# A change to a kernel

A Trainium2 kernel in raw Bass. Each change is traced through the code before it is run; then its result is given, and at the end why.

## The inputs

From the reference program:

~~~python
D_MODEL = 2048
BATCH = 1
SEQ = 256
DEPTH = 2
GRID_W = 64
CTX_LEN = 256
N_MIXERS = 2
N_HEADS = 16
N_KV_HEADS = 4
HEAD_DIM = D_MODEL // N_HEADS
KV_GROUP = N_HEADS // N_KV_HEADS
KV_DIM = N_KV_HEADS * HEAD_DIM
QKV_DIM = D_MODEL + 2 * KV_DIM
ROPE_THETA = 10000.0
Q_BLOCK = 128
N_FOURIER_GROUPS = 8
FOURIER_GROUP_DIM = D_MODEL // N_FOURIER_GROUPS
D_FF = 4 * D_MODEL
N_MOD = 6
EPS = 1e-6
N_ATTN_LAYERS = (DEPTH + N_MIXERS - 1) // N_MIXERS
N_FOURIER_LAYERS = DEPTH // N_MIXERS
kernel_name = "hybrid_gqa_fourier_dit_block"
_drawn_inputs = setup_inputs
def setup_inputs(seed: int = 0) -> dict:
    key = jax.random.key(seed)
    ks = jax.random.split(key, 16)
    f32 = jnp.float32
    def normal(k, shape, std):
        return jax.random.normal(k, shape, f32) * std
    return {
        "x": normal(ks[0], (BATCH, SEQ, D_MODEL), 1.0),
        "c": normal(ks[1], (BATCH, D_MODEL), 1.0),
        "ctx": normal(ks[2], (BATCH, CTX_LEN, D_MODEL), 1.0),
        "c_ctx": normal(ks[3], (D_MODEL,), 1.0),
        "ada_w": normal(ks[4], (DEPTH, D_MODEL, N_MOD * D_MODEL), 0.02),
        "ada_b": normal(ks[5], (DEPTH, N_MOD * D_MODEL), 0.05),
        "norm_mix_g": 1.0 + normal(ks[6], (DEPTH, D_MODEL), 0.02),
        "norm_mlp_g": 1.0 + normal(ks[7], (DEPTH, D_MODEL), 0.02),
        "attn_w_qkv": normal(ks[8], (N_ATTN_LAYERS, D_MODEL, QKV_DIM), D_MODEL ** -0.5),
        "attn_q_norm_g": 1.0 + normal(ks[9], (N_ATTN_LAYERS, HEAD_DIM), 0.02),
        "attn_k_norm_g": 1.0 + normal(ks[10], (N_ATTN_LAYERS, HEAD_DIM), 0.02),
        "attn_w_o": normal(ks[11], (N_ATTN_LAYERS, D_MODEL, D_MODEL), D_MODEL ** -0.5),
        "fourier_w_o": normal(ks[12], (N_FOURIER_LAYERS, D_MODEL, D_MODEL), D_MODEL ** -0.5),
        "mlp_w1": normal(ks[13], (DEPTH, D_MODEL, D_FF), D_MODEL ** -0.5),
        "mlp_w2": normal(ks[14], (DEPTH, D_FF, D_MODEL), D_FF ** -0.5),
        "final_norm_g": 1.0 + normal(ks[15], (D_MODEL,), 0.02),
    }
def setup_inputs(seed=0):
    import zlib
    import numpy as np
    out = dict(_drawn_inputs(seed))
    spreads = {}
    factors = {'norm_mix_g': 8.0,
     'norm_mlp_g': 2.786,
     'attn_q_norm_g': 8.0,
     'attn_k_norm_g': 8.0,
     'final_norm_g': 2.774}
    for name, (base, spread) in spreads.items():
        noise = np.random.default_rng([zlib.crc32(name.encode()), seed]).standard_normal(out[name].shape)
        drawn = base * np.exp(spread * noise) if base else spread * noise
        out[name] = __import__('jax').numpy.asarray(drawn.astype(out[name].dtype))
    for name, factor in factors.items():
        out[name] = (out[name] * factor).astype(out[name].dtype)
    return out
~~~

## The kernel

This version passes the check below. Parts that the changes do not touch are left out, as marked.

~~~python
from contextlib import ExitStack
import numpy as np
import concourse.bass as bass
from concourse import mybir
F32 = mybir.dt.float32
F32R = mybir.dt.float32r
ALU = mybir.AluOpType
ACT = mybir.ActivationFunctionType
AX_X = mybir.AxisListType.X
P = 128
D = 2048
KT = D // P
T = 256
HEADS, KV_HEADS, HD = 16, 4, 128
D_FF = 8192
FT = D_FF // P
GRID_W = 64
EPS = 1e-6
ROOT_D = float(D) ** 0.5
ROOT_HD = float(HD) ** 0.5
SCALE = float(HD) ** -0.5
NC = 1024
# ... lines 23 to 35 stand in the diff
N_MISC = 114
def layer_block(nc, x, c, ctx_in, c_ctx, ada_w, ada_b, norm_mix_g, norm_mlp_g, w_qkv, q_g, k_g, w_o,
                fourier_w, w1, w2, final_g, ident_in, swap_in, rope_in, dft_in, out):
    stack = ExitStack()
    base = [(nc.sbuf_base + 31) // 32 * 32]
    def place(name, shape, dt, at):
        return nc.alloc_sbuf_tensor_at(name, shape, dt, offset=at)
    def sb(name, shape, dt=F32):
        at = base[0]
        base[0] += (int(np.prod(shape[1:])) * 4 + 31) // 32 * 32
        return place(name, shape, dt, at)
    xT = sb("xT", [P, KT, T])
    h_hi = sb("h_hi", [P, KT, T], F32R)
    h_lo = sb("h_lo", [P, KT, T], F32R)
    shared = base[0]
    base[0] += 65536
    raw = sb("raw", [P, RAW, 2, NC])
# ... lines 53 to 58 stand in the diff
    swap = sb("swap", [P, P])
    bias_col = sb("bias_col", [P, 192])
    mod_col = sb("mod_col", [P, 192])
# ... lines 62 to 67 stand in the diff
    rstd = sb("rstd", [P, 2, T])
    assert base[0] <= nc.sbuf_usable_end, base[0]
    x_rows = place("x_rows", [P, 2, D], F32, shared)
# ... lines 71 to 76 stand in the diff
    hc_lo = place("hc_lo", [P, KT, T], F32R, shared + 16384)
    qT = place("qT", [P, HEADS, T], F32, shared)
    prob = place("prob", [P, 3, 2 * T], F32, shared + 16384)
    probT = place("probT", [P, 2, 4, T], F32, shared + 22528)
    kT = place("kT", [P, KV_HEADS, 2 * T], F32, shared + 32768)
    vS = place("vS", [P, 4, KV_HEADS * HD], F32, shared + 40960)
    hsq = place("hsq", [P, 2, 2 * T], F32, shared + 49152)
# ... lines 84 to 95 left out
    ps = stack.enter_context(nc.psum_tensor("ps", [P, 8, 512], F32))
    def sem(name):
        return stack.enter_context(nc.semaphore(name))
    raw_in = [sem(f"raw_in{i}") for i in range(RAW)]
    ada_in = [sem(f"ada_in{i}") for i in range(2)]
    small_in = sem("small_in")
    x_in = sem("x_in")
# ... lines 103 to 114 stand in the diff
    sig_ready = sem("sig_ready")
    silu_ready = sem("silu_ready")
    start_mods = sem("start_mods")
    a_ready = sem("a_ready")
    rows_T = sem("rows_T")
    rows_out = sem("rows_out")
    sq_ready = sem("sq_ready")
    sq_used = sem("sq_used")
# ... lines 123 to 131 left out
    v_out = sem("v_out")
# ... lines 133 to 138 left out
    head_ready = sem("head_ready")
# ... lines 140 to 171 left out
    w2_v = [w2[l].rearrange("(g q k p) n -> g q p k n", p=P, k=2, q=4) for l in range(2)]
    ada_v = [ada_w[l].rearrange("(t p) (m n) -> m t p n", p=P, n=D) for l in range(2)]
    block = stack.enter_context(nc.Block())
# ... lines 175 to 192 stand in the diff
            for q in range(8):
                load_piece(P_Q + 8 * b + q, wqkv_v[q, :, :, b * NC:(b + 1) * NC])
        for l in range(2):
            for b in range(2):
                for q in range(8):
                    load_piece(P_WO[l] + 8 * b + q, wo_v[l][q, :, :, b * NC:(b + 1) * NC])
            with sp.Fori(0, 4) as it:
# ... lines 200 to 206 left out
        sp.wait_ge(out_done, 32)
    @block.gpsimd
    def _(pool):
        def load_ada(n, src):
            if n >= 2:
                pool.wait_ge(ada_used, n - 1)
            pool.dma_start(ada_raw[:, n % 2, :], src).then_inc(ada_in[n % 2], 16)
        def load_ada_in_loop(n, src, it, stride, ticks):
            pool.wait_ge(ticked, it * stride + ticks)
            pool.wait_ge(ada_used, it * stride + (n - 1))
            nc.gpsimd.tensor_tensor(tick[:, 0:1], tick[:, 1:2], tick[:, 1:2], ALU.add).then_inc(ticked, 1)
            pool.dma_start(ada_raw[:, n % 2, :], src).then_inc(ada_in[n % 2], 16)
# ... lines 219 to 225 left out
        for s in range(2):
            lay, m = SUMS[7 + s]
            with pool.Fori(0, 8) as g:
                src = ada_w[lay, :, m * D:(m + 1) * D].rearrange("(g a p) n -> g a p n", a=2, p=P)
                for a in range(2):
                    load_ada_in_loop(16 * (7 + s) + a, src[g, a], g, 2, 64 + 16 * s + a + 1)
        for t in range(KT):
            load_ada(16 * 9 + t, ada_v[1][SUMS[9][1], t])
    @block.scalar
    def _(act):
# ... lines 236 to 246 stand in the diff
            act.wait_ge(held, held_before)
            act.wait_ge(wait_sem, value)
            act.activation(sig[:, 0:1], sig[:, 1:2], ACT.Copy).then_inc(held, 1)
        def split_block(first, hook=None, it=None, stride=0, pieces=8):
            for p in range(pieces):
                if hook:
                    hook(p)
                for s in (first + 2 * p + LOOKAHEAD, first + 2 * p + 1 + LOOKAHEAD):
                    if it is not None or s < LAST_SLICE:
                        split_hi(s, it, stride)
        def square_pair(n, i, src):
            if 8 * n + i >= 2:
                act.wait_ge(sq_used, 8 * n + i - 1)
            act.activation(sq[:, i % 2], src[:, 2 * i:2 * i + 2, :], ACT.Square).then_inc(sq_ready, 1)
# ... lines 261 to 263 left out
        def modulate(n, i, shift, dst):
# ... lines 265 to 270 left out
            act.activation(dst[:, 2 * i:2 * i + 2, :], tn[:, i % 2], ACT.Copy).then_inc(hhi_ready, 1)
        act.wait_ge(ticked, 1)
        act.activation(tick[:, 2:3], tick[:, 1:2], ACT.Copy).then_inc(held, 1)
        act.activation(tick[:, 3:4], tick[:, 1:2], ACT.Copy).then_inc(u_ready, 1)
        act.dma_start(vec_rows[0:96, 0, :], ada_b[0].rearrange("(t p) -> t p", p=P)).then_inc(small_in, 16)
        act.dma_start(vec_rows[0:96, 1, :], ada_b[1].rearrange("(t p) -> t p", p=P)).then_inc(small_in, 16)
        for r, n, v in ((V_C, 16, c[0]), (V_CC, 16, c_ctx), (V_FIN, 16, final_g), (V_QG, 1, q_g[0]), (V_KG, 1, k_g[0])):
            act.dma_start(vec_rows[r:r + n, 2, :], v.rearrange("(t p) -> t p", p=P)).then_inc(small_in, 16)
        act.dma_start(vec_rows[V_MIX:V_MIX + 32, 2, :], norm_mix_g.rearrange("l (t p) -> (l t) p", p=P)).then_inc(small_in, 16)
        act.dma_start(vec_rows[V_MLP:V_MLP + 32, 2, :], norm_mlp_g.rearrange("l (t p) -> (l t) p", p=P)).then_inc(small_in, 16)
        act.dma_start(ident[:, :], ident_in).then_inc(small_in, 16)
        act.dma_start(swap[:, :], swap_in).then_inc(small_in, 16)
        act.dma_start(rope[:, :, :], rope_in.rearrange("a p t -> p a t")).then_inc(small_in, 16)
        act.dma_start(x_rows[:, :, :], x[0].rearrange("(a p) d -> p a d", p=P)).then_inc(x_in, 16)
# ... lines 285 to 298 stand in the diff
                act.wait_ge(t_ready, c0 + 1)
                for k in range(2):
                    kt = 2 * i + k
                    act.activation(tn[:, n, k], tn[:, n, k], ACT.Identity, bias=shift[:, kt:kt + 1],
                                   scale=a_col[:, n, kt:kt + 1]).then_inc(mod_done, 1)
                act.wait_ge(mod_done, 2 * (c0 + 1))
                act.activation(dst[:, 2 * i:2 * i + 2, :], tn[:, n], ACT.Copy).then_inc(hhi_ready, 1)
# ... lines 306 to 308 left out
        act.wait_ge(slice_done, 2 * P_Q)
        for g in range(KV_HEADS):
            act.activation(kT[:, g, :], ps[:, g, :], ACT.Copy).then_inc(k_out, 1)
# ... lines 312 to 327 left out
        for b in range(2):
            act.wait_ge(slice_done, 2 * P_Q + 16 * (b + 1))
            for i in range(4):
                act.activation(qT[:, 8 * b + 2 * i:8 * b + 2 * i + 2, :].rearrange("p a t -> p (a t)"),
                               ps[:, 4 * b + i, :], ACT.Copy).then_inc(q_out, 1)
# ... lines 333 to 337 left out
        for n in range(37):
# ... lines 339 to 345 left out
            if 0 <= m < 32:
# ... lines 347 to 350 left out
                act.activation(probT[:, h % 2, :, qt * P:(qt + 1) * P],
                               ps[:, 3 + m % 2, :].rearrange("p (s q) -> p s q", s=4), ACT.Copy).then_inc(probT_out, 1)
            if n >= 5 and n % 2 == 1:
                h = (n - 5) // 2
                act.wait_ge(pv_ready, h + 1)
                act.activation(h_hi[:, h, :], ps[:, 5 + h % 2, 0:T], ACT.Copy).then_inc(o_hi_ready, 1)
        for l in range(2):
            n = 2 + 2 * l
            if l == 1:
                act.wait_ge(slice_done, 2 * P_WO[1])
# ... lines 361 to 367 left out
                act.activation(dft_hi[:, :, :], dft[:, :, :], ACT.Copy).then_inc(dft_hi_ready, 1)
# ... lines 369 to 371 left out
                for g in range(9):
                    if g < 8:
                        for nt in range(2):
# ... lines 375 to 377 left out
                            act.activation(z_hi[:, g % 2, nt, :], ps[:, 2 * (g % 2) + nt, :], ACT.Copy).then_inc(zhi_ready, 1)
                    if g + 2 < 8:
                        modulate(3, g + 2, mod_col[:, 96:112], h_hi)
                    if g >= 1:
                        act.wait_ge(y_mm, g)
                        act.activation(h_hi[:, 2 * g - 2:2 * g, :].rearrange("p a t -> p (a t)"), ps[:, 4 + (g - 1) % 2, :],
                                       ACT.Copy, scale=1.0 / T).then_inc(yhi_ready, 1)
# ... lines 385 to 393 left out
            def relu_square(blk, it=None):
                b = blk % 2
                count = 32 * l + 4 * blk
                if it is None:
                    act.wait_ge(slice_done, 2 * P_UP[l] + 16 * (blk + 1))
                    f0 = 8 * blk
                    rows = u[:, f0:f0 + 8, :]
                else:
                    hold(slice_done, it * 32 + (2 * P_UP[l] + 16 * (blk + 1)), it * 4 + (12 * l - 3 + 2 * b))
                    rows = u[:, bass.ds(it * 16 + 8 * blk, 8), :]
# ... lines 404 to 410 left out
                act.activation(rows, rows, ACT.Square).then_inc(u_ready, 1)
# ... lines 412 to 419 left out
            def u_hi(s, i, g=None):
                slot = i % 4
                if g is None:
                    src = u[:, 2 * i:2 * i + 2, :]
                else:
                    src = u[:, bass.ds(g * 8 + 2 * i, 2), :]
                act.activation(h_hi[:, 2 * slot:2 * slot + 2, :], src, ACT.Copy).then_inc(uhi_ready, 1)
            for s in range(2):
                first = 2 * P_DOWN[l] + 64 * s
                if s == 0:
                    act.wait_ge(slice_done, first)
# ... lines 431 to 458 left out
        for tt in range(2):
            act.wait_ge(fin_out, 4 * tt + 4)
            act.dma_start(out[0, tt * P:(tt + 1) * P, :], y_rows[:, tt, :]).then_inc(out_done, 16)
    @block.vector
    def _(dve):
        def split_lo(s, it=None, stride=0):
            if it is None:
                dve.wait_ge(hi_ready, s + 1)
            else:
                dve.wait_ge(hi_ready, it * stride + (s + 1))
            nc.vector.tensor_tensor(w_lo[:, s % SPLIT, :], raw[:, s // 2 % RAW, s % 2, :],
                                    w_hi[:, s % SPLIT, :].bitcast(F32), ALU.subtract).then_inc(lo_ready, 1)
        def ada_step(n, first, t, it=None, stride=0):
# ... lines 472 to 475 left out
            else:
                dve.wait_ge(ada_in[n % 2], it * (8 * stride) + 16 * (n // 2 + 1))
                dve.wait_ge(ada_used, it * stride + n)
            if isinstance(t, int):
                col = silu[:, t, 0:1]
            else:
                col = silu[:, bass.ds(t, 1), 0:1].rearrange("p a b -> p (a b)")
            if first:
                ins = nc.vector.tensor_scalar(ada_sum[:, :], ada_raw[:, n % 2, :], col, None, ALU.mult)
            else:
# ... lines 486 to 499 stand in the diff
                                           ALU.mult).then_inc(dve_step, 1)
            steps[0] += 1
            dve.wait_ge(dve_step, steps[0])
# ... lines 503 to 506 left out
        def step(ins):
            ins.then_inc(dve_step, 1)
            steps[0] += 1
            dve.wait_ge(dve_step, steps[0])
        def make_rstd(n, bank, slot):
            norms[0] = n + 1
            if n >= 2:
                dve.wait_ge(t_ready, 8 * n)
            dve.wait_ge(sq_used, 8 * n + 8)
            step(nc.vector.tensor_scalar(rstd[:, slot, :], ps[:, bank, 0:T], EPS * D, None, ALU.add))
            nc.vector.reciprocal(rstd[:, slot, :], rstd[:, slot, :]).then_inc(var_ready, 1)
        def normalise(i, src, slot, r):
# ... lines 519 to 521 left out
            nc.vector.tensor_tensor(tn[:, slot], src[:, 2 * i:2 * i + 2, :],
                                    rstd[:, r:r + 1, :].to_broadcast([P, 2, T]), ALU.mult).then_inc(t_ready, 1)
        def lower(c0, i, slot, hi, lo):
            lowered[slot] = c0 + 1
# ... lines 526 to 533 stand in the diff
                    ada(p)
                for s in (first + 2 * p + LOOKAHEAD, first + 2 * p + 1 + LOOKAHEAD):
                    split_lo(s, it, stride)
        def add_gated(l, m, wait, bank0, tiles):
            dve.wait_ge(*wait)
            for j in range(8):
                kt = tiles + j
                ins = nc.vector.scalar_tensor_tensor(xT[:, kt, :], ps[:, bank0 + j // 2, (j % 2) * T:(j % 2 + 1) * T],
# ... lines 542 to 568 stand in the diff
        def lower_both(i):
            for n, hi, lo in ((0, h_hi, h_lo), (1, hc_hi, hc_lo)):
                lower(2 * i + n, i, n, hi, lo)
# ... lines 572 to 581 left out
        dve.wait_ge(slice_done, 2 * P_Q)
        for st in range(4):
            nc.vector.tensor_copy(vS[:, st, :], ps[:, 4 + st, :]).then_inc(v_out, 1)
# ... lines 585 to 599 left out
        def head_rope(r, bank):
            heads = 1 if r < 4 else 2
            dve.wait_ge(hswap_ready, r + 1)
            dst = head_src(r)[:, 0:heads * T].rearrange("p (a t) -> p a t", a=heads)
            sw = ps[:, bank, 0:heads * T].rearrange("p (a t) -> p a t", a=heads)
# ... lines 605 to 607 left out
            if r:
                dve.wait_ge(head_ready, r)
            step(nc.vector.tensor_tensor(rot, sw, sin, ALU.mult))
            step(nc.vector.tensor_tensor(dst, dst, cos, ALU.mult))
            nc.vector.tensor_tensor(dst, dst, rot, ALU.add).then_inc(head_ready, 1)
        def head_hook(r0, bank):
            def hook(p):
                if p % 2 == 0:
                    if p:
                        head_rope(r0 + p // 2 - 1, bank + 1)
                    head_var(r0 + p // 2, bank)
                else:
                    head_norm(r0 + p // 2)
            return hook
        for b in range(2):
            split_block(2 * P_Q + 16 * b, head_hook(4 * b, 5 if b == 0 else 1),
                        lambda p: ada_step(16 + 8 * b + p, b == 0 and p == 0, 8 * b + p))
            head_rope(4 * b + 3, 6 if b == 0 else 2)
        for r in range(8, 12):
# ... lines 627 to 633 stand in the diff
                step(nc.vector.tensor_reduce(nmax[:, n, 0:1], ps[:, n % 3, :], AX_X, ALU.max))
                nc.vector.tensor_scalar(nmax[:, n, 1:2], nmax[:, n, 0:1], -SCALE, None, ALU.mult).then_inc(max_ready, 1)
            m = n - 1
            if 0 <= m < 32:
                dve.wait_ge(exp_ready, m + 1)
                step(nc.vector.reciprocal(nmax[:, m, 3:4], nmax[:, m, 2:3]))
                nc.vector.tensor_scalar(prob[:, m % 3, :], prob[:, m % 3, :], nmax[:, m, 3:4], None,
                                        ALU.mult).then_inc(prob_ready, 1)
            if n >= 5 and n % 2 == 1:
                h = (n - 5) // 2
                dve.wait_ge(o_hi_ready, h + 1)
                nc.vector.tensor_tensor(h_lo[:, h, :], ps[:, 5 + h % 2, 0:T], h_hi[:, h, :].bitcast(F32),
                                        ALU.subtract).then_inc(o_ready, 1)
        for l in range(2):
            n = 2 + 2 * l
            if l == 1:
# ... lines 650 to 652 left out
                nc.vector.tensor_tensor(dft_lo[:, :, :], dft[:, :, :], dft_hi[:, :, :].bitcast(F32),
                                        ALU.subtract).then_inc(dft_ready, 1)
# ... lines 655 to 659 left out
                for g in range(9):
                    if g < 8:
                        for nt in range(2):
                            dve.wait_ge(zhi_ready, 2 * g + nt + 1)
                            nc.vector.tensor_tensor(z_lo[:, g % 2, nt, :], ps[:, 2 * (g % 2) + nt, :],
                                                    z_hi[:, g % 2, nt, :].bitcast(F32), ALU.subtract).then_inc(z_ready, 1)
# ... lines 666 to 669 left out
                    if g >= 1:
                        dve.wait_ge(yhi_ready, g)
                        nc.vector.scalar_tensor_tensor(h_lo[:, 2 * g - 2:2 * g, :].rearrange("p a t -> p (a t)"),
                                                       ps[:, 4 + (g - 1) % 2, :], 1.0 / T,
                                                       h_hi[:, 2 * g - 2:2 * g, :].rearrange("p a t -> p (a t)").bitcast(F32),
                                                       ALU.mult, ALU.subtract).then_inc(y_ready, 1)
            s = 2 if l == 0 else 9
            for b in range(2):
                split_block(2 * P_WO[l] + 16 * b, None,
# ... lines 679 to 685 stand in the diff
            normalise(1, xT, 1, 0)
            lower(8 * n, 0, 0, h_hi, h_lo)
            def feed(p):
                if p < 6:
                    normalise(p + 2, xT, p % 2, 0)
                if p < 7:
                    lower(8 * n + p + 1, p + 1, (p + 1) % 2, h_hi, h_lo)
            for b in range(2):
# ... lines 694 to 707 stand in the diff
                    dve.wait_ge(uhi_ready, 64 * l + 32 * s + i + 1)
                    src = u[:, 2 * i:2 * i + 2, :]
                else:
                    dve.wait_ge(uhi_ready, g * 4 + (64 * l + 32 * s + i + 1))
                    src = u[:, bass.ds(g * 8 + 2 * i, 2), :]
                nc.vector.tensor_tensor(h_lo[:, 2 * slot:2 * slot + 2, :], src,
                                        h_hi[:, 2 * slot:2 * slot + 2, :].bitcast(F32), ALU.subtract).then_inc(ulo_ready, 1)
            for s in range(2):
                first = 2 * P_DOWN[l] + 64 * s
# ... lines 717 to 732 left out
                for p in range(28, 32):
                    if p < 31:
                        u_lo(s, p + 1)
                    elif s == 0:
# ... lines 737 to 739 left out
                    for q in (0, 1):
                        if first + 2 * p + q + LOOKAHEAD < LAST_SLICE:
# ... lines 742 to 748 stand in the diff
        nc.vector.tensor_scalar(a_col[:, 5, :], misc[:, V_FIN:V_FIN + KT], ROOT_D, None, ALU.mult)
        make_rstd(5, 0, 0)
        for i in range(8):
            if i >= 2:
                dve.wait_ge(fin_ready, 2 * (i - 1))
            normalise(i, xT, i % 2, 0)
        for tt in range(2):
            for i in range(4):
                dve.wait_ge(fin_T, 4 * tt + i + 1)
                nc.vector.tensor_copy(y_rows[:, tt, 512 * i:512 * (i + 1)], ps[:, 1 + (4 * tt + i) % 4, :]).then_inc(fin_out, 1)
    @block.tensor
    def _(pe):
        mm = nc.tensor.matmul
        def three(dst, w_h, w_l, m_h, m_l, start, stop):
            mm(dst, w_h, m_h, start=start, stop=False, skip_group_check=True)
            mm(dst, w_h, m_l, start=False, stop=False, skip_group_check=True)
# ... lines 765 to 832 stand in the diff
                    three(ps[:, j, st * T:(st + 1) * T], w_hi[:, s % SPLIT, w], w_lo[:, s % SPLIT, w], hh[:, s, :], hl[:, s, :],
                          s == 0 and st == 0, s == 15)
            for st in range(4):
                hh, hl = (h_hi, h_lo) if st < 2 else (hc_hi, hc_lo)
                tok = slice((st % 2) * P, (st % 2 + 1) * P)
# ... lines 838 to 845 stand in the diff
                pe.wait_ge(hvar_ready, r)
            mm(ps[:, bank, :], ones[:, :], hsq[:, r % 2, :], start=True, stop=True).then_inc(hss_ready, 1)
        def head_swap(r, bank):
            pe.wait_ge(hnorm_ready, r + 1)
            if r >= 1:
                pe.wait_ge(head_ready, r)
            src = kT[:, r, :] if r < 4 else qT[:, 2 * (r - 4):2 * (r - 4) + 2, :].rearrange("p a t -> p (a t)")
            mm(ps[:, bank, :], swap[:, :], src, start=True, stop=True).then_inc(hswap_ready, 1)
        for b in range(2):
            for s in range(16):
# ... lines 856 to 867 stand in the diff
                if s % 4 == 3:
                    head_swap(4 * b + s // 4, 6 if b == 0 else 2)
                project_slice(2 * P_Q + 16 * b + s, 4 * b, s, s == 0, s == 15)
        for r in range(8, 12):
            if r == 8:
# ... lines 873 to 886 stand in the diff
            m = n - 2
            if 0 <= m < 32:
# ... lines 889 to 891 left out
                for st in range(4):
                    ins = nc.tensor.transpose(ps[:, 3 + m % 2, st * P:(st + 1) * P], prob[:, m % 3, st * P:(st + 1) * P], ident[:, :])
                ins.then_inc(probT_ready, 1)
            if n >= 4 and n % 2 == 0:
# ... lines 896 to 900 left out
                for st in range(4):
                    ins = mm(ps[:, 5 + h % 2, 0:T], vS[:, st, g * HD:(g + 1) * HD], probT[:, h % 2, st, :], start=(st == 0), stop=(st == 3))
                ins.then_inc(pv_ready, 1)
        for l in range(2):
            n = 2 + 2 * l
            if l == 1:
                sum_squares(3, 0)
                def stage1(g):
# ... lines 909 to 911 left out
                    for nt in range(2):
                        tok = slice(nt * P, (nt + 1) * P)
                        for k in range(2):
                            ins = three(ps[:, 2 * (g % 2) + nt, :], h_hi[:, 2 * g + k, tok], h_lo[:, 2 * g + k, tok],
                                        dft_hi[:, k, 0:2 * T], dft_lo[:, k, 0:2 * T], k == 0, k == 1)
                        ins.then_inc(z_mm, 1)
                def stage2(g):
# ... lines 919 to 921 left out
                    for ct in range(2):
                        for cs in range(2):
                            for nt in range(2):
                                c0 = cs * T + ct * P
                                r0 = cs * 2 * T
                                ins = three(ps[:, 4 + g % 2, ct * T:(ct + 1) * T], z_hi[:, g % 2, nt, c0:c0 + P],
                                            z_lo[:, g % 2, nt, c0:c0 + P], dft_hi[:, nt, r0:r0 + T], dft_lo[:, nt, r0:r0 + T],
                                            ct == 0 and cs == 0 and nt == 0, cs == 1 and nt == 1)
                    ins.then_inc(y_mm, 1)
                pe.wait_ge(dft_ready, 1)
                pe.wait_ge(rstd_ready, 4)
                pe.wait_ge(mod_ready, 9)
# ... lines 934 to 939 left out
            for b in range(2):
                for s in range(16):
# ... lines 942 to 950 left out
                        if b == 0:
                            pe.wait_ge(y_ready, s // 2 + 1)
# ... lines 953 to 960 stand in the diff
                for b in range(2):
                    for s in range(16):
                        if s % 2 == 0:
# ... lines 964 to 975 stand in the diff
                    for i in range(4):
                        piece = i0 + i
                        if g is None:
                            pe.wait_ge(ulo_ready, 64 * l + 32 * sw + piece + 1)
                        else:
                            pe.wait_ge(ulo_ready, g * 4 + (64 * l + 32 * sw + piece + 1))
# ... lines 982 to 989 stand in the diff
                group(None, 0, True, False)
                with pe.Fori(1, 7) as g:
                    group(g, 0, False, False)
                group(None, 28, False, True)
# ... lines 994 to 1003 stand in the diff
            for i in range(4):
                v = 4 * tt + i
                if tt == 0:
# ... lines 1007 to 1009 left out
                for k in range(4):
                    ins = nc.tensor.transpose(ps[:, 1 + v % 4, k * P:(k + 1) * P], yT[:, 4 * i + k, tt * P:(tt + 1) * P], ident[:, :])
                ins.then_inc(fin_T, 1)
    stack.close()
def constants():
    ident = np.eye(P, dtype=np.float32)
# ... lines 1016 to 1022 left out
    row, col = (tok // GRID_W).astype(np.float32), (tok % GRID_W).astype(np.float32)
# ... lines 1024 to 1050 left out
~~~

## The check

Each version is built for the chip and then run in the instruction-level simulator with its race detector on. The run must end, and the outputs must be finite and agree with the reference within bounds. A version can fail by a data race, a semaphore race, a deadlock, NaN or inf, wrong values, a read of memory that it has not written, or a refusal by the build. The simulator fills memory that was never written with NaN and refuses most reads of bytes that still belong to an earlier tile. The race detector takes semaphore waits and drains, with what follows from them, as order. Queue order serves between TensorE's matmuls and transposes, except in the row-tile case below; on another engine it does not order a compute instruction's write after an earlier compute instruction's read, whatever the distance. It also counts as data races, when nothing orders them, two engines on one PSUM bank and 32-partition quadrant, reads included; two matmuls from different row tiles of one tiling mode into one bank and quadrant; and two Pool instructions in which different Q7 cores both read or both write the same 16 partitions, the cores being counted from each operand's start partition. A wait on an engine's compute instruction covers its earlier compute instructions. Most reads of SBUF or PSUM bytes last written under another tensor's name are refused, padding included.

## Change 1, to the kernel above

~~~diff
--- before.py
+++ after.py
@@ -23,13 +23,13 @@
 RAW = 4
 SPLIT = 4
 LOOKAHEAD = 4
-START_ADA = 2 * KT
-P_KV = 0
-P_Q = 8
-P_WO = (24, 168)
-P_UP = (40, 184)
-P_DOWN = (104, 248)
-N_PIECES = 312
+START = 2 * KT
+P_KV = START
+P_Q = P_KV + 8
+P_WO = (P_Q + 16, P_Q + 160)
+P_UP = (P_WO[0] + 16, P_WO[1] + 16)
+P_DOWN = (P_UP[0] + 64, P_UP[1] + 64)
+N_PIECES = P_DOWN[1] + 64
 LAST_SLICE = 2 * N_PIECES
 SUMS = [(0, 2), (0, 3), (0, 4), (1, 0), (1, 1), (1, 2), (1, 3), (0, 5), (1, 4), (1, 5)]
 V_C, V_CC, V_MIX, V_MLP, V_FIN, V_QG, V_KG = 0, 16, 32, 64, 96, 112, 113
@@ -53,6 +53,7 @@
     w_hi = sb("w_hi", [P, SPLIT, NC], F32R)
     w_lo = sb("w_lo", [P, SPLIT, NC], F32R)
     ada_raw = sb("ada_raw", [P, 2, D])
+    base_ada_sum = base[0]
     ada_sum = sb("ada_sum", [P, D])
     ident = sb("ident", [P, P])
     ones = sb("ones", [P, P])
@@ -62,6 +63,8 @@
     misc = sb("misc", [P, N_MISC])
     silu = sb("silu", [P, KT, 2])
     sig = sb("sig", [P, 32])
+    start_sum = sb("start_sum", [P, 2 * KT, 2])
+    mod_sum = sb("mod_sum", [P, KT])
     tick = sb("tick", [P, 4])
     modc_col = sb("modc_col", [P, 32])
     a_col = sb("a_col", [P, 6, KT])
@@ -71,6 +74,8 @@
     c_rows = place("c_rows", [P, 2, D], F32, shared + 16384)
     ctxT = place("ctxT", [P, KT, T], F32, shared + 32768)
     vec_rows = place("vec_rows", [P, 3, P], F32, shared + 59392)
+    start_rows = place("start_rows", [4, 2 * D], F32, shared)
+    silu4 = place("silu4", [P, KT, P], F32R, base_ada_sum)
     sq = place("sq", [P, 2, 2, T], F32, shared + 49152)
     tn = place("tn", [P, 2, 2, T], F32, shared + 53248)
     hc_hi = place("hc_hi", [P, KT, T], F32R, shared)
@@ -103,12 +108,16 @@
     ctx_rows_in = sem("ctx_rows_in")
     dft_in_sem = sem("dft_in_sem")
     ones_set = sem("ones_set")
-    start_ada_used = sem("start_ada_used")
+    silu4_zero = sem("silu4_zero")
+    silu4_ready = sem("silu4_ready")
+    start_out = sem("start_out")
+    start_T = sem("start_T")
+    modT_ready = sem("modT_ready")
+    mod_part = sem("mod_part")
     hi_ready = sem("hi_ready")
     lo_ready = sem("lo_ready")
     slice_done = sem("slice_done")
     ada_used = sem("ada_used")
-    modsum_ready = sem("modsum_ready")
     mod_ready = sem("mod_ready")
     vec_T = sem("vec_T")
     vec_ready = sem("vec_ready")
@@ -175,18 +184,14 @@
     @block.sync
     def _(sp):
         def load_piece(piece, src, it=None, stride=0):
-            if it is None and piece < RAW:
-                sp.wait_ge(start_ada_used, START_ADA - RAW + piece + 1)
-            elif it is None:
-                sp.wait_ge(lo_ready, 2 * (piece - RAW) + 2)
+            if it is None:
+                if piece >= RAW:
+                    sp.wait_ge(lo_ready, 2 * (piece - RAW) + 2)
             else:
                 sp.wait_ge(lo_ready, 2 * stride * it + (2 * (piece - RAW) + 2))
             sp.dma_start(raw[:, piece % RAW, :, :], src).then_inc(raw_in[piece % RAW], 16)
-        for n in range(START_ADA):
-            if n >= RAW:
-                sp.wait_ge(start_ada_used, n - RAW + 1)
-            dst = raw[:, n % RAW, :, :].rearrange("p k n -> p (k n)")
-            sp.dma_start(dst, ada_v[0][n // KT, n % KT]).then_inc(raw_in[n % RAW], 16)
+        for n in range(START):
+            load_piece(n, ada_v[0][n // KT, n % KT].rearrange("p (k n) -> p k n", k=2))
         for q in range(8):
             load_piece(P_KV + q, wqkv_v[q, :, :, D:D + NC])
         for b in range(2):
@@ -236,11 +241,11 @@
         def split_hi(s, it=None, stride=0):
             piece = s // 2
             if it is None:
-                act.wait_ge(raw_in[piece % RAW], 128 + 16 * (piece // RAW + 1))
+                act.wait_ge(raw_in[piece % RAW], 16 * (piece // RAW + 1))
                 if s >= SPLIT:
                     act.wait_ge(slice_done, s - SPLIT + 1)
             else:
-                act.wait_ge(raw_in[piece % RAW], it * (stride // 2 // RAW * 16) + (128 + 16 * (piece // RAW + 1)))
+                act.wait_ge(raw_in[piece % RAW], it * (stride // 2 // RAW * 16) + 16 * (piece // RAW + 1))
                 act.wait_ge(slice_done, it * stride + (s - SPLIT + 1))
             act.activation(w_hi[:, s % SPLIT, :], raw[:, piece % RAW, s % 2, :], ACT.Copy).then_inc(hi_ready, 1)
         def hold(wait_sem, value, held_before):
@@ -285,14 +290,28 @@
         act.dma_start(c_rows[:, :, :], ctx_in[0].rearrange("(a p) d -> p a d", p=P)).then_inc(ctx_rows_in, 16)
         act.wait_ge(vec_ready, 3)
         act.activation(sig[:, :], misc[:, 0:32], ACT.Sigmoid).then_inc(sig_ready, 1)
-        for n, src in enumerate((xT, ctxT)):
-            act.wait_ge(rows_out, 8 * n + 8)
-            for i in range(8):
-                square_pair(n, i, src)
+        act.wait_ge(silu_ready, 1)
+        act.wait_ge(silu4_zero, 1)
+        act.activation(silu4[:, :, 0:4:2], silu[:, :, :], ACT.Copy).then_inc(silu4_ready, 1)
+        def start_rows_out(m):
+            act.wait_ge(slice_done, 32 * (m + 1))
+            act.activation(start_rows[:, m * D:(m + 1) * D], ps[0:4, 4:8, :].rearrange("p b n -> p (b n)"),
+                           ACT.Copy).then_inc(start_out, 1)
+        def start_hook(n):
+            if n == 16:
+                act.wait_ge(rows_T, 16)
+                start_rows_out(0)
+            if n >= 16:
+                st = (n - 16) // 8
+                if n % 8 == 0:
+                    act.wait_ge(rows_out, 8 * st + 8)
+                square_pair(st, n % 8, (xT, ctxT)[st])
+        for s in range(LOOKAHEAD):
+            split_hi(s)
+        split_block(0, start_hook, pieces=START)
+        start_rows_out(1)
         root(0, 0)
         root(1, 1)
-        for s in range(LOOKAHEAD):
-            split_hi(s)
         def both(i):
             for n, dst, shift in ((0, h_hi, mod_col), (1, hc_hi, modc_col)):
                 c0 = 2 * i + n
@@ -486,14 +505,21 @@
                 ins = nc.vector.scalar_tensor_tensor(ada_sum[:, :], ada_raw[:, n % 2, :], col, ada_sum[:, :],
                                                      ALU.mult, ALU.add)
             ins.then_inc(ada_used, 1)
-        def take_mod(i, bank, col, it=None):
+        def take_mod(i, bank0, col, it=None):
+            for b in range(4):
+                if it is None:
+                    dve.wait_ge(modT_ready, 4 * i + b + 1)
+                else:
+                    dve.wait_ge(modT_ready, it * 4 + (4 * i + b + 1))
+                nc.vector.tensor_reduce(mod_sum[:, 4 * b:4 * b + 4], ps[:, bank0 + b, :].rearrange("p (f k) -> p f k", f=4),
+                                        AX_X, ALU.add).then_inc(mod_part, 1)
             if it is None:
-                dve.wait_ge(modsum_ready, i + 1)
+                dve.wait_ge(mod_part, 4 * i + 4)
                 dst, bias = mod_col[:, col:col + 16], bias_col[:, col:col + 16]
             else:
-                dve.wait_ge(modsum_ready, it + (i + 1))
+                dve.wait_ge(mod_part, it * 4 + (4 * i + 4))
                 dst, bias = mod_col[:, bass.ds(it * 16 + col, 16)], bias_col[:, bass.ds(it * 16 + col, 16)]
-            nc.vector.tensor_tensor(dst, ps[:, bank, 0:16], bias, ALU.add).then_inc(mod_ready, 1)
+            nc.vector.tensor_tensor(dst, mod_sum[:, :], bias, ALU.add).then_inc(mod_ready, 1)
         def gain(n, g0, scale_cols, wait):
             dve.wait_ge(*wait)
             nc.vector.scalar_tensor_tensor(a_col[:, n, :], scale_cols, 1.0, misc[:, g0:g0 + KT], ALU.add,
@@ -526,8 +552,8 @@
             dve.wait_ge(hhi_ready, c0 + 1)
             nc.vector.tensor_tensor(lo[:, 2 * i:2 * i + 2, :], tn[:, slot],
                                     hi[:, 2 * i:2 * i + 2, :].bitcast(F32), ALU.subtract).then_inc(h_ready, 1)
-        def split_block(first, hook=None, ada=None, it=None, stride=0):
-            for p in range(8):
+        def split_block(first, hook=None, ada=None, it=None, stride=0, pieces=8):
+            for p in range(pieces):
                 if hook:
                     hook(p)
                 if ada:
@@ -542,27 +568,35 @@
                                                      mod_col[:, 96 * l + 16 * m + kt:96 * l + 16 * m + kt + 1],
                                                      xT[:, kt, :], ALU.mult, ALU.add)
                 ins.then_inc(x_added, 1)
+        nc.vector.memset(silu4[:, :, :].bitcast(F32), 0.0).then_inc(silu4_zero, 1)
         nc.vector.memset(ones[:, :], 1.0).then_inc(ones_set, 1)
         for i, (dst, w) in enumerate(((bias_col[:, 0:96], 96), (bias_col[:, 96:192], 96), (misc[:, :], N_MISC))):
             dve.wait_ge(vec_T, 3)
-            nc.vector.tensor_copy(dst, ps[:, 6, i * P:i * P + w]).then_inc(vec_ready, 1)
+            nc.vector.tensor_copy(dst, ps[:, 0, i * P:i * P + w]).then_inc(vec_ready, 1)
         dve.wait_ge(sig_ready, 1)
         nc.vector.tensor_tensor(silu[:, :, :], misc[:, 0:32].rearrange("p (a t) -> p t a", a=2),
                                 sig[:, :].rearrange("p (a t) -> p t a", a=2), ALU.mult).then_inc(silu_ready, 1)
-        for v in range(16):
-            dst = (xT if v < 8 else ctxT)[:, 2 * (v % 8):2 * (v % 8) + 2, :].rearrange("p a t -> p (a t)")
-            dve.wait_ge(rows_T, v + 1)
-            nc.vector.tensor_copy(dst, ps[:, v % 4, :]).then_inc(rows_out, 1)
-        make_rstd(0, 4, 0)
-        make_rstd(1, 5, 1)
-        dve.wait_ge(start_ada_used, START_ADA)
-        sums = ps[:, 7, 0:64].rearrange("p (m a) -> p m a", a=2)
-        nc.vector.tensor_tensor(mod_col[:, 0:32], sums[:, :, 0], bias_col[:, 0:32], ALU.add).then_inc(start_mods, 1)
-        nc.vector.tensor_tensor(modc_col[:, :], sums[:, :, 1], bias_col[:, 0:32], ALU.add).then_inc(start_mods, 1)
+        dve.wait_ge(silu4_ready, 1)
+        nc.vector.tensor_tensor(silu4[:, :, 1:4:2], silu[:, :, :], silu4[:, :, 0:4:2].bitcast(F32),
+                                ALU.subtract).then_inc(silu4_ready, 1)
+        def start_hook(n):
+            if 2 <= n < 18:
+                v = n - 2
+                dst = (xT if v < 8 else ctxT)[:, 2 * (v % 8):2 * (v % 8) + 2, :].rearrange("p a t -> p (a t)")
+                dve.wait_ge(rows_T, v + 1)
+                nc.vector.tensor_copy(dst, ps[:, v % 2, :]).then_inc(rows_out, 1)
+        for s in range(LOOKAHEAD):
+            split_lo(s)
+        split_block(0, start_hook, pieces=START)
+        make_rstd(0, 2, 0)
+        make_rstd(1, 3, 1)
+        dve.wait_ge(start_T, 1)
+        step(nc.vector.tensor_reduce(start_sum[:, :, :].rearrange("p f a -> p (f a)"),
+                                     ps[:, 0, 0:P].rearrange("p (f h) -> p f h", h=2), AX_X, ALU.add))
+        nc.vector.tensor_tensor(mod_col[:, 0:32], start_sum[:, :, 0], bias_col[:, 0:32], ALU.add).then_inc(start_mods, 1)
+        nc.vector.tensor_tensor(modc_col[:, :], start_sum[:, :, 1], bias_col[:, 0:32], ALU.add).then_inc(start_mods, 1)
         gain(0, V_MIX, mod_col[:, 16:32], (start_mods, 2))
         gain(1, V_MIX, modc_col[:, 16:32], (start_mods, 2))
-        for s in range(LOOKAHEAD):
-            split_lo(s)
         def norm_both(i):
             for n, src in ((0, xT), (1, ctxT)):
                 normalise(i, src, n, n)
@@ -627,7 +661,7 @@
             head_var(r, 1)
             head_norm(r)
             head_rope(r, 2)
-        take_mod(1, 3, 48)
+        take_mod(1, 0, 48)
         for n in range(37):
             if n < 32:
                 dve.wait_ge(score_ready, n + 1)
@@ -679,7 +713,7 @@
                             lambda p: ada_step(16 * s + 8 * b + p, b == 0 and p == 0, 8 * b + p))
                 add_gated(l, 2, (slice_done, 2 * P_WO[l] + 16 * (b + 1)), 4 * b, 8 * b)
             lay, m = SUMS[s]
-            take_mod(s, 3, 96 * lay + 16 * m)
+            take_mod(s, 0, 96 * lay + 16 * m)
             gain(n, V_MLP + KT * l, mod_col[:, 96 * l + 64:96 * l + 80], (mod_ready, s + 1))
             make_rstd(n, 0, 0)
             normalise(0, xT, 0, 0)
@@ -694,14 +728,14 @@
                 split_block(2 * P_UP[l] + 16 * b, feed if b == 0 else None,
                             (lambda p: ada_step(48 + 8 * b + p, b == 0 and p == 0, 8 * b + p)) if l == 0 else None)
             if l == 0:
-                take_mod(3, 3, 96)
+                take_mod(3, 0, 96)
             with dve.Fori(1, 4) as it:
                 for b in range(2):
                     split_block(2 * P_UP[l] + 16 * b, None,
                                 (lambda p: ada_step(48 + 8 * b + p, b == 0 and p == 0, 8 * b + p, it, 16)) if l == 0 else None,
                                 it, 32)
                 if l == 0:
-                    take_mod(3, 3, 96, it)
+                    take_mod(3, 0, 96, it)
             def u_lo(s, i, g=None):
                 slot = i % 4
                 if g is None:
@@ -742,7 +776,7 @@
                             split_lo(first + 2 * p + q + LOOKAHEAD)
                 if l == 0:
                     lay, m = SUMS[7 + s]
-                    take_mod(7 + s, 7 if s == 0 else 3, 96 * lay + 16 * m)
+                    take_mod(7 + s, 4 if s == 0 else 0, 96 * lay + 16 * m)
                     if s == 0:
                         dve.wait_ge(mod_ready, 8)
                 add_gated(l, 5, (slice_done, first + 64), 4 * s, 8 * s)
@@ -765,68 +799,80 @@
             return mm(dst, w_l, m_h, start=False, stop=stop, skip_group_check=True)
         def tile_out(bank0, j):
             return ps[:, bank0 + j // 2, (j % 2) * T:(j % 2 + 1) * T]
-        def project_slice(s, bank0, rows, first, last, it=None, stride=0, before_last_bank=None):
+        def project_slice(s, bank0, rows, first, last, it=None, stride=0, before_bank=None):
             if it is None:
                 pe.wait_ge(lo_ready, s + 1)
             else:
                 pe.wait_ge(lo_ready, it * stride + (s + 1))
             for j in range(8):
-                if j == 6 and before_last_bank:
-                    before_last_bank()
+                if j % 2 == 0 and before_bank:
+                    before_bank(j // 2)
                 w = slice(j * P, (j + 1) * P)
                 ins = three(tile_out(bank0, j), w_hi[:, s % SPLIT, w], w_lo[:, s % SPLIT, w], h_hi[:, rows, :],
                             h_lo[:, rows, :], first and j % 2 == 0, last)
             ins.then_inc(slice_done, 1)
-        def sum_ada(i, bank, it=None):
+        def turn_ada(i, bank0, it=None):
             if it is None:
                 pe.wait_ge(ada_used, 16 * (i + 1))
             else:
                 pe.wait_ge(ada_used, it * 16 + 16 * (i + 1))
-            for f in range(16):
-                ins = mm(ps[:, bank, f:f + 1], ada_sum[:, f * P:(f + 1) * P], ones[:, 0:1], start=(f == 0), stop=(f == 15),
-                         skip_group_check=True)
-            ins.then_inc(modsum_ready, 1)
+            for b in range(4):
+                for f in range(4):
+                    w = slice((4 * b + f) * P, (4 * b + f + 1) * P)
+                    ins = nc.tensor.transpose(ps[:, bank0 + b, f * P:(f + 1) * P], ada_sum[:, w], ident[:, :])
+                ins.then_inc(modT_ready, 1)
+        def sum_pair(n, bank, i):
+            pe.wait_ge(sq_ready, 8 * n + i + 1)
+            for k in range(2):
+                ins = mm(ps[:, bank, 0:T], ones[:, :], sq[:, i % 2, k, :], start=(i == 0 and k == 0), stop=(i == 7 and k == 1))
+            ins.then_inc(sq_used, 1)
         def sum_squares(n, bank):
             for i in range(8):
-                pe.wait_ge(sq_ready, 8 * n + i + 1)
-                for k in range(2):
-                    ins = mm(ps[:, bank, 0:T], ones[:, :], sq[:, i % 2, k, :], start=(i == 0 and k == 0), stop=(i == 7 and k == 1))
-                ins.then_inc(sq_used, 1)
+                sum_pair(n, bank, i)
         pe.wait_ge(small_in, 16 * 12)
         for i, n in enumerate((96, 96, N_MISC)):
-            nc.tensor.transpose(ps[:, 6, i * P:i * P + n], vec_rows[0:n, i, :], ident[0:n, 0:n]).then_inc(vec_T, 1)
-        for v in range(16):
+            nc.tensor.transpose(ps[:, 0, i * P:i * P + n], vec_rows[0:n, i, :], ident[0:n, 0:n]).then_inc(vec_T, 1)
+        def turn_rows(v):
             if v == 0:
                 pe.wait_ge(x_in, 16)
+                pe.wait_ge(vec_ready, 3)
             if v == 8:
                 pe.wait_ge(ctx_rows_in, 16)
-            if v >= 4:
-                pe.wait_ge(rows_out, v - 3)
+            if v >= 2:
+                pe.wait_ge(rows_out, v - 1)
             src = x_rows if v < 8 else c_rows
             for k in range(2):
                 for tt in range(2):
                     f = 2 * (v % 8) + k
-                    ins = nc.tensor.transpose(ps[:, v % 4, k * T + tt * P:k * T + (tt + 1) * P], src[:, tt, f * P:(f + 1) * P],
+                    ins = nc.tensor.transpose(ps[:, v % 2, k * T + tt * P:k * T + (tt + 1) * P], src[:, tt, f * P:(f + 1) * P],
                                               ident[:, :])
             ins.then_inc(rows_T, 1)
+        pe.wait_ge(silu4_ready, 2)
         pe.wait_ge(ones_set, 1)
-        sum_squares(0, 4)
-        sum_squares(1, 5)
-        pe.wait_ge(silu_ready, 1)
-        for n in range(START_ADA):
+        for n in range(START):
             m, t = n // KT, n % KT
-            pe.wait_ge(raw_in[n % RAW], 16 * (n // RAW + 1))
-            for f in range(16):
-                c0 = 2 * (16 * m + f)
-                ins = mm(ps[:, 7, c0:c0 + 2], raw[:, n % RAW, f // 8, (f % 8) * P:(f % 8 + 1) * P], silu[:, t, :],
-                         start=(n == 0 and f == 0), stop=(t == KT - 1), skip_group_check=True)
-            ins.then_inc(start_ada_used, 1)
+            if n == KT:
+                pe.wait_ge(start_out, 1)
+            for k in range(2):
+                s = 2 * n + k
+                pe.wait_ge(lo_ready, s + 1)
+                for h in range(2):
+                    bank, cols = 4 + 2 * k + h, slice(512 * h, 512 * (h + 1))
+                    mm(ps[:, bank, :], silu4[:, t, :], w_hi[:, s % SPLIT, cols], start=(t == 0), stop=False)
+                    ins = mm(ps[:, bank, :], silu4[:, t, :], w_lo[:, s % SPLIT, cols], start=False, stop=(t == KT - 1))
+                ins.then_inc(slice_done, 1)
+            if n < 16:
+                turn_rows(n)
+            if n >= 16:
+                sum_pair((n - 16) // 8, 2 + (n - 16) // 8, n % 8)
+        pe.wait_ge(start_out, 2)
+        for f in range(2 * KT):
+            ins = nc.tensor.transpose(ps[:, 0, 4 * f:4 * f + 4], start_rows[:, f * P:(f + 1) * P], ident[0:4, 0:4])
+        ins.then_inc(start_T, 1)
         for s in range(16):
             if s % 2 == 0:
                 pe.wait_ge(h_ready, s + 2)
-            pe.wait_ge(lo_ready, s + 1)
-            if s == 0:
-                pe.wait_ge(start_mods, 2)
+            pe.wait_ge(lo_ready, 2 * P_KV + s + 1)
             for j in range(4):
                 w = slice(j * P, (j + 1) * P)
                 for st, (hh, hl) in enumerate(((h_hi, h_lo), (hc_hi, hc_lo))):
@@ -838,8 +884,8 @@
                 ins = three(ps[:, 4 + st, :], hh[:, s, tok], hl[:, s, tok], w_hi[:, s % SPLIT, 512:1024],
                             w_lo[:, s % SPLIT, 512:1024], s == 0, s == 15)
             ins.then_inc(slice_done, 1)
-        pe.wait_ge(v_out, 1)
-        sum_ada(0, 4)
+        pe.wait_ge(v_out, 4)
+        turn_ada(0, 4)
         def head_ss(r, bank):
             pe.wait_ge(hsq_ready, r + 1)
             if r >= 1:
@@ -856,12 +902,10 @@
                 if s == 0 and b == 0:
                     pe.wait_ge(k_out, 4)
                 if s == 0 and b == 1:
-                    pe.wait_ge(v_out, 4)
-                    pe.wait_ge(mod_ready, 1)
                     pe.wait_ge(head_ready, 4)
                 if s % 4 == 1:
                     if s == 1 and b == 0:
-                        pe.wait_ge(v_out, 4)
+                        pe.wait_ge(mod_part, 4)
                     if s == 1 and b == 1:
                         pe.wait_ge(q_out, 4)
                     head_ss(4 * b + s // 4, 5 if b == 0 else 1)
@@ -873,14 +917,15 @@
                 pe.wait_ge(head_ready, 8)
             head_ss(r, 1)
             head_swap(r, 2)
-        sum_ada(1, 3)
+        pe.wait_ge(head_ready, 12)
+        turn_ada(1, 0)
         for n in range(36):
             if n < 32:
                 h, qt = n // 2, n % 2
                 if n == 0:
                     pe.wait_ge(head_ready, 12)
                     pe.wait_ge(q_out, 8)
-                    pe.wait_ge(mod_ready, 2)
+                    pe.wait_ge(mod_part, 8)
                 if n >= 3:
                     pe.wait_ge(exp_ready, n - 2)
                 mm(ps[:, n % 3, :], qT[:, h, qt * P:(qt + 1) * P], kT[:, h // 4, :], start=True, stop=True).then_inc(score_ready, 1)
@@ -953,8 +998,9 @@
                     project_slice(2 * P_WO[l] + 16 * b + s, 4 * b, s, s == 0, s == 15)
             pe.wait_ge(x_added, 8 + 32 * l)
             s0 = 2 if l == 0 else 9
-            sum_ada(s0, 3)
+            turn_ada(s0, 0)
             pe.wait_ge(x_added, 16 + 32 * l)
+            pe.wait_ge(mod_part, 4 * s0 + 4)
             sum_squares(n, 0)
             pe.wait_ge(rstd_ready, n + 1)
             with pe.Fori(0, 4) as it:
@@ -964,12 +1010,12 @@
                             pe.wait_ge(h_ready, 8 * n + s // 2 + 1)
                         hook = None
                         if s == 0 and b == 0 and l == 0:
-                            def hook():
-                                pe.wait_ge(mod_ready, it + 3)
+                            def hook(bank):
+                                pe.wait_ge(mod_part, it * 4 + (9 + bank))
                         project_slice(2 * P_UP[l] + 16 * b + s, 4 * b, s, s == 0, s == 15, it, 32, hook)
                     pe.wait_ge(u_ready, it * 2 + (8 * l + b + 1))
                 if l == 0:
-                    sum_ada(3, 3, it)
+                    turn_ada(3, 0, it)
             for sw in range(2):
                 first = 2 * P_DOWN[l] + 64 * sw
                 def group(g, i0, head, tail):
@@ -982,8 +1028,8 @@
                         for k in range(2):
                             hook = None
                             if head and i == 0 and k == 0 and l == 0:
-                                def hook():
-                                    pe.wait_ge(mod_ready, 7 + sw)
+                                def hook(bank):
+                                    pe.wait_ge(mod_part, 4 * (6 + sw) + bank + 1)
                             project_slice(first + 2 * piece + k, 4 * sw, 2 * i + k, head and i == 0 and k == 0,
                                           tail and i == 3 and k == 1, g, 8, hook)
                 pe.wait_ge(u_ready, 8 * l + 8 + sw)
@@ -994,10 +1040,10 @@
                 if l == 0:
                     if sw == 0:
                         pe.wait_ge(u_ready, 9)
-                        sum_ada(7, 7)
+                        turn_ada(7, 4)
                     else:
                         pe.wait_ge(x_added, 24)
-                        sum_ada(8, 3)
+                        turn_ada(8, 0)
             pe.wait_ge(x_added, 32 + 32 * l)
         sum_squares(5, 0)
         for tt in range(2):
~~~

### Trace

1. The diff in order.
- Constants: the ada start slices become pieces 0..31, so P_KV=32, P_Q=40, P_WO=(56,200), P_UP=(72,216), P_DOWN=(136,280), N_PIECES=344.
- SBUF: `start_sum` (256 B), `mod_sum` (64 B); `start_rows` at `shared`; `silu4` over `ada_sum`.
- Semaphores: `start_ada_used`, `modsum_ready` go; six come.
- SP: one `load_piece` path. ACT: `raw_in` loses its 128, `silu4` hi copy, `start_rows_out`, hook, `split_block(0, …, pieces=32)`.
- DVE: `take_mod` reduces four banks; zeroing and low part of `silu4`; row copies from banks 0,1; rstd from banks 2,3; `start_sum`.
- PE: `turn_ada` transposes into four banks, per-bank hooks, `sum_pair`, start matmuls in banks 4..7, moved waits.

2. Space. The printed `sb` calls sum to 16384 + 32768 + 65536 + 32768 + 3·16384 + 8192 + 3·512 + 2·768 + 480 + 2·128 + 256 + 64 + 32 + 128 + 384 + 2048 = 211520 B, up 320 from 211200. The Trainium skill gives about 208 KiB usable. About 1,300 B remain; the exact base is not printed. The growth looks affordable.

3. Piece renumbering. Piece n uses slot n%4 and its load is number n//4 of that slot, so `16 * (piece // RAW + 1)` is right: piece 32 waits 144, the old 128+16. Slices move by 64, a multiple of SPLIT, so `s % SPLIT` keeps its slots. The KV wait becomes `2 * P_KV + s + 1`, 65 for s=0. Both engines end `split_block(0, pieces=32)` with slices 66 and 67, so the deleted lookahead loops are replaced. The KV `split_block` calls lie in left-out lines.

4. Start pipeline, deadlock? ACT trip p splits 2p+4 and 2p+5, needing `slice_done` 2p+1 and 2p+2, that is, PE's n=p. PE n=0 needs `lo_ready` 1, 2, given by the lookahead. DVE hook 2 waits `rows_T` 1, which PE gives after n=0, needing only slices 0 and 1. At n=15 PE issues `turn_rows(15)`, waiting `rows_out` 14, given by DVE hook 15 (v=13), which needs `turn_rows(13)`. At n=16 PE waits `start_out` 1; ACT hook 16 waits `rows_T` 16 and `slice_done` 32, both issued before that PE wait. Squares: ACT hook 18 needs `sq_used` 1, from PE n=16; hook 24 needs `rows_out` 16, from DVE hook 17. At the end slice 67 needs `slice_done` 64. No cycle.

5. `silu4`. The memset covers all 128 columns; ACT waits `silu4_zero` and writes columns 0, 2; DVE waits `silu4_ready` 1 and writes 1, 3 from `silu` minus the high part. PE waits 2. Only ACT can supply the first count, since DVE increments after its wait. No column is unwritten. `ada_sum` shares the bytes: its first write is a DVE `ada_step`, after DVE waited `start_T`, a PE instruction later than every `silu4` read. `ada_sum` is then written under its own name before its transposes. The memset writes through `.bitcast(F32)`; the Trainium skill does not say that this is refused.

6. Start values. `bank = 4 + 2k + h` holds columns 512(2k+h), so banks 4:8 flattened give 2048 columns in order. Rows 0..3 are hi0, lo0, hi1, lo1. Each of 32 transposes puts four values at 4f; reducing pairs gives (f, a) for 64 results, matching `start_sum`. f=0..15 is m=0, 16..31 is m=1, matching `mod_col[:, 0:32]`. High and low weights are both multiplied, so all four products enter.

7. `start_rows` covers the first 16384 B of the shared area, as `x_rows` did. ACT writes after `rows_T` 16, so the reads of `x_rows` are over. `hc_hi` is written there by ACT after `t_ready`, which DVE gives after `start_T`. Closed.

8. PSUM in the start. Is bank 0 free for the start transposes after row copy v=14? PE itself waited only `rows_out` 14 in `turn_rows`, but `lo_ready` for later slices comes from DVE instructions after hooks 16 and 17, and so covers copies 14 and 15. The vector copies of bank 0 are closed by `vec_ready` 3 at v=0. Row banks 0, 1, square banks 2, 3 and start banks 4..7 are disjoint, so no `first_mm` clears another open group. ACT's bank reads are fenced by `start_out` 1 and 2. The removed `start_mods` wait: PE's K projection waits `h_ready`, a DVE increment after the `start_sum` reduce and both rstd reads.

9. `take_mod`. Transposed block f holds column 128f+q on partition q; reducing 128 entries gives f=4b..4b+3, in `mod_sum` order. `mod_part` 4i+4 orders the final add after its reduces. May the next call's reduce overwrite `mod_sum` before the previous add has read it? DVE queue order does not settle this. The next reduce waits `modT_ready`, which PE gives after `ada_used` 16(i+1); that last `ada_step` follows the previous add on DVE, so a covering wait exists. In the loop the counts 4·it+12+b+1 run 13..28 with the same chain.

10. `ada_sum` reuse: `take_mod` waits all four `modT_ready` counts, so the next first `ada_step` comes after the transposes. The call for i=0 is in left-out lines.

11. Four-bank reach of `turn_ada`.
- i=0, banks 4..7: `v_out` 4 before; `mod_part` 4 before `head_ss` in bank 5. Q's first half writes 0..3.
- i=1, banks 0..3: `q_out` 4 and `head_ready` 12 before; `mod_part` 8 before scores.
- i=2, 9: `x_added` 8+32l frees banks 0..3; `mod_part` 12 or 40 precedes `sum_squares`.
- Up loop: `u_ready` starts with one dummy count, so after b=1 the value 2it+2 means blocks 0..2it are out, including this trip's banks 0..3. The hook at it=1 waits 13..16, bank by bank; at it=3, 21..24.
- Down: sw=0 waits 25..28 (i=6). i=7 uses banks 4..7 after `u_ready` 9, all eight blocks; sw=1 waits 29..32.
- i=8, banks 0..3 after `x_added` 24; its reads precede `x_added` 32 on DVE, which PE waits before layer 1.
Reduce b and transposes b+1 are in different banks. Each closes.

12. Operands: every VectorE reduce takes one PSUM input and writes fp32; ACT reads 2048 PSUM elements, below the skill's 4K limit; PE writes fp32. Legal on these counts.

13. Weighing: no printed line gives a race, a cycle or a wrong index. The riskiest new access is the `mod_sum` overwrite and the four-bank transposes, closed by the `ada_used` to `modT_ready` chain and the `mod_part` hooks. Residual doubt rests on the bitcast memset and the small space margin. The forecast is a pass.

Verdict before the run: it passes the check (chance of passing: 80 in 100).

### Result

The version passed the check.

## Why change 1 passed

A near version deadlocked:

~~~text
DeadlockException: Deadlock detected!
simulate(): machine quiescent with 17 timeline(s) still parked — deadlock:
  core 0 I-1252: parked on SemWait { wait: SyncWait { sync_type: semaphore, id: 128, ant_name: Some("rows_T"), wait_mode: sem_ge_imm, wait_value: Some(16), wait_reg: None }, receive_overhead_ns: 4 }
  core 0 I-143: parked on SemWait { wait: SyncWait { sync_type: semaphore, id: 118, ant_name: Some("lo_ready"), wait_mode: sem_ge_imm, wait_value: Some(38), wait_reg: None }, receive_overhead_ns: 0 }
[cut]
~~~

From that version to this one:

~~~diff
--- before.py
+++ after.py
@@ -581,6 +581,6 @@
                                 ALU.subtract).then_inc(silu4_ready, 1)
         def start_hook(n):
-            if 4 <= n < 20:
-                v = n - 4
+            if 2 <= n < 18:
+                v = n - 2
                 dst = (xT if v < 8 else ctxT)[:, 2 * (v % 8):2 * (v % 8) + 2, :].rearrange("p a t -> p (a t)")
                 dve.wait_ge(rows_T, v + 1)
@@ -862,6 +862,6 @@
                     ins = mm(ps[:, bank, :], silu4[:, t, :], w_lo[:, s % SPLIT, cols], start=False, stop=(t == KT - 1))
                 ins.then_inc(slice_done, 1)
-            if 2 <= n < 18:
-                turn_rows(n - 2)
+            if n < 16:
+                turn_rows(n)
             if n >= 16:
                 sum_pair((n - 16) // 8, 2 + (n - 16) // 8, n % 8)
~~~

The place most easily broken is the handover at `n == KT`. ACT's `start_hook(16)` runs `act.wait_ge(rows_T, 16)` before `start_rows_out(0)` raises `start_out`. PE stands at `pe.wait_ge(start_out, 1)` before its own trip 16. So all sixteen row turns must be issued by PE trip 15, which `if n < 16: turn_rows(n)` does.

In the near version `turn_rows(n - 2)` gave only v=0..13, `rows_T` 14, by then; v=15 came at trip 17. ACT waited for 16, PE for `start_out`: a cycle. The message shows a wait on `rows_T` 16, likely ACT's. The other, `lo_ready` 38, is likely SP's for piece 22 (2·18+2). It fits: ACT had split up to slice 35, so `lo_ready` could reach only 36.

The vector hunk is needed too. `turn_rows(15)` waits `rows_out` 14, the copy v=13. With `v = n - 4` that copy stands in hook 17, after the low split of slices 36 and 37, whose high parts ACT makes only after its hook 16; by the code that also closes a cycle. Such a version would stop even earlier, at `turn_rows(2)` in PE trip 2: its `rows_out` 1 would come from hook 4, after slices 10 and 11, which need `slice_done` 8 from PE trip 3 (not run alone). With `v = n - 2` it stands in hook 15.

The deciding rule, that a wait ends only when increments issued ahead of it in the cycle suffice, follows from the code's counts; the message confirms the deadlock.

On a chip. No chip run of this version is shown, and a pass in the simulator leaves that open.

The trace in hindsight. The forecast was right. Step 4 decided it: it put `turn_rows(15)` at n=15, its `rows_out` 14 at DVE hook 15, and both `rows_T` 16 and `slice_done` 32 ahead of PE's `start_out` wait.

Step 13 named the `mod_sum` overwrite and the four-bank transposes as riskiest; the near version broke at step 4's handover instead.

Steps 3 and 10 said that calls lie in left-out lines. Step 5's first `ada_step` rests on such lines too, without saying so.

The pass settles both doubts of step 13 for the build: the bitcast memset and the space margin.

To carry over. When work of several engines is interleaved into one software pipeline, check at each trip with a cross-engine handover that every count it waits for is issued by trips before the partner's own wait, including the counts those trips need from a third engine.
